# A change to a kernel

A Trainium2 kernel in Tile for eight cores. Each change is traced through the code before it is run; then its result is given, and at the end why.

## The inputs

From the reference program:

~~~python
D_MODEL = 1024
BATCH = 1
SEQ = 512
DEPTH = 2
MIX_WIDTH = D_MODEL
DIFF_HEADS = 4
DIFF_D = D_MODEL // 16
DIFF_DV = 2 * DIFF_D
GLA_HEADS = 4
GLA_DV = D_MODEL // 8
GLA_DK = GLA_DV // 2
GLA_GATE_RANK = 16
GLA_GATE_NORMALIZER = 16.0
GLA_CHUNK = 64
PEER_HEADS = 8
PEER_N_KEYS = 128
PEER_N_EXPERTS = PEER_N_KEYS * PEER_N_KEYS
PEER_D_KEY = 256
PEER_TOPK = 16
PEER_TOKEN_BLOCK = 128
ATTN_Q_BLOCK = 128
RMS_EPS = 1e-6
IN_SIZES = (
    DIFF_HEADS * 2 * DIFF_D,
    DIFF_HEADS * 2 * DIFF_D,
    DIFF_HEADS * DIFF_DV,
    GLA_HEADS * GLA_DK,
    GLA_HEADS * GLA_DK,
    GLA_HEADS * GLA_DV,
    GLA_HEADS * GLA_DV,
    GLA_GATE_RANK,
)
IN_COLS = sum(IN_SIZES)
kernel_name = "hymba_diffattn_gla_peer"
_drawn_inputs = setup_float32
def setup_float32(seed: int = 0) -> dict:
    key = jax.random.key(0)
    ks = jax.random.split(key, 20)
    def nrm(k, shape, scale):
        return jax.random.normal(k, shape, jnp.float32) * scale
    return {
        "x": nrm(ks[0], (BATCH, SEQ, D_MODEL), 1.0),
        "attn_norm_w": 1.0 + nrm(ks[1], (DEPTH, D_MODEL), 0.02),
        "w_in": nrm(ks[2], (DEPTH, D_MODEL, IN_COLS), D_MODEL ** -0.5),
        "diff_q_norm_w": 1.0 + nrm(ks[3], (DEPTH, DIFF_D), 0.02),
        "diff_k_norm_w": 1.0 + nrm(ks[4], (DEPTH, DIFF_D), 0.02),
        "lambda_q1": nrm(ks[5], (DEPTH, DIFF_D), 0.1),
        "lambda_k1": nrm(ks[6], (DEPTH, DIFF_D), 0.1),
        "lambda_q2": nrm(ks[7], (DEPTH, DIFF_D), 0.1),
        "lambda_k2": nrm(ks[8], (DEPTH, DIFF_D), 0.1),
        "diff_out_norm_w": 1.0 + nrm(ks[9], (DEPTH, DIFF_DV), 0.02),
        "gla_gate_w2": nrm(ks[10], (DEPTH, GLA_GATE_RANK, GLA_HEADS * GLA_DK), GLA_GATE_RANK ** -0.5),
        "gla_gate_b": nrm(ks[11], (DEPTH, GLA_HEADS * GLA_DK), 0.01),
        "gla_out_norm_w": 1.0 + nrm(ks[12], (DEPTH, GLA_DV), 0.02),
        "w_out": nrm(ks[13], (DEPTH, MIX_WIDTH, D_MODEL), MIX_WIDTH ** -0.5),
        "ffn_norm_w": 1.0 + nrm(ks[14], (DEPTH, D_MODEL), 0.02),
        "peer_w_q": nrm(ks[15], (DEPTH, D_MODEL, PEER_HEADS * PEER_D_KEY), D_MODEL ** -0.5),
        "peer_sub_keys": nrm(ks[16], (DEPTH, PEER_HEADS, 2, PEER_N_KEYS, PEER_D_KEY // 2),
                             (PEER_D_KEY // 2) ** -0.5),
        "peer_u": nrm(ks[17], (DEPTH, PEER_N_EXPERTS, D_MODEL), D_MODEL ** -0.5),
        "peer_v": nrm(ks[18], (DEPTH, PEER_N_EXPERTS, D_MODEL), PEER_HEADS ** -0.5),
    }
def setup_float32(seed=0):
    import zlib
    import numpy as np
    out = dict(_drawn_inputs(seed))
    spreads = {}
    factors = {'gla_gate_b': 4.12}
    for name, (base, spread) in spreads.items():
        noise = np.random.default_rng([zlib.crc32(name.encode()), seed]).standard_normal(out[name].shape)
        drawn = base * np.exp(spread * noise) if base else spread * noise
        out[name] = __import__('jax').numpy.asarray(drawn.astype(out[name].dtype))
    for name, factor in factors.items():
        out[name] = (out[name] * factor).astype(out[name].dtype)
    return out
def setup_inputs():
    return {k: jnp.asarray(v).astype(jnp.bfloat16) for k, v in setup_float32(0).items()}
~~~

## The kernel

This version passes the check below. Parts that the changes do not touch are left out, as marked.

~~~python
import math
import ml_dtypes
import numpy as np
import concourse.bass as bass
from concourse import mybir
F32 = mybir.dt.float32
BF = mybir.dt.bfloat16
HF = mybir.dt.float16
I32 = mybir.dt.int32
ALU = mybir.AluOpType
AF = mybir.ActivationFunctionType
AX = mybir.AxisListType
GROUPS = [list(range(8))]
EPS = 1e-6
NEG = -30000.0
AXES = ("core_a", "core_b", "hbm")
def input_shard_spec():
    return {
        "x": (None, AXES, None),
        "peer_u": (None, AXES, None),
        "peer_v": (None, AXES, None),
    }
class Region:
    def __init__(self, pool, base, size):
        self.pool, self.base, self.size, self.cur = pool, base, size, 0
    def t(self, shape, dtype, name):
        n = int(np.prod(shape[1:])) * mybir.dt.size(dtype)
        n = (n + 31) // 32 * 32
        off = self.cur
        self.cur += n
        assert self.cur <= self.size, (name, self.cur, self.size)
        return self.pool.tile(list(shape), dtype, name=name, tag=name, offset=self.base + off)
    def reset(self):
        self.cur = 0
# ... lines 35 to 37 left out
    same = (p[:, None] // 64) == (f[None, :] // 64)
    pt, ft = p[:, None] % 64, f[None, :] % 64
    cf = np.zeros((128, 392), np.float32)
# ... lines 41 to 59 left out
def kernel(tc, ins, outs):
# ... lines 61 to 64 left out
    V, S, P, T = nc.vector, nc.scalar, nc.gpsimd, nc.tensor
    with tc.sbuf_pool(name="sb", bufs=1) as sb, tc.psum_pool(name="ps", bufs=1) as pp:
        W0, X0, U0, V0, ST0, SK0, H0, M0 = 0, 49408, 98560, 131328, 164096, 172288, 176384, 184576
        misc = Region(sb, M0, 212800 - M0)
        vreg = Region(sb, V0, 32768)
        wreg = Region(sb, W0, 49408)
        cnt = [0]
        def bank(name, dt=F32, n=512):
            cnt[0] += 1
            return pp.tile([128, n], dt, name=f"{name}_{cnt[0]}", tag="b", bufs=6)
        def trbank():
            cnt[0] += 1
            return pp.tile([128, 1024], BF, name=f"tr_{cnt[0]}", tag="tr", bufs=2)
        cf = misc.t([128, 392], F32, "cf")
# ... lines 79 to 84 left out
        maskadd = misc.t([128, 512], HF, "maskadd")
        ident, dbase, iota, glam = cb[:, 0:128], cb[:, 128:192], cb[:, 192:320], cb[:, 320:448]
        ident32 = cf[:, 264:392]
# ... lines 88 to 90 left out
        hT = misc.t([128, 8, 64], HF, "hT")
        vecT = misc.t([128, 40], F32, "vecT")
        wbc = misc.t([128, 4, 128], BF, "wbc")
        w2a = misc.t([17, 2, 256], BF, "w2a")
        lrT = misc.t([17, 64], HF, "lrT")
        coef = misc.t([128, 2], F32, "coef")
        qkw = misc.t([128, 2], F32, "qkw")
        qblk = misc.t([128, 4, 128], HF, "qblk")
        qd32 = misc.t([128, 2, 128], F32, "qd32")
        qd16 = misc.t([128, 2, 128], HF, "qd16")
        ablk = misc.t([128, 2, 128], HF, "ablk")
        kdblk = misc.t([128, 2, 128], HF, "kdblk")
        pblk = misc.t([128, 2, 8, 128], HF, "pblk")
        xw = misc.t([128, 8, 64], F32, "xw")
        sq = misc.t([128, 512], BF, "sq")
        rstd = misc.t([128, 64], F32, "rstd")
        xb = misc.t([128, 4, 128], BF, "xb")
        nwt = misc.t([128, 4, 64], F32, "nwt")
        def rsqrt(y, x, scale, z=0):
            n = y.shape[-1]
            a, t = nwt[:, 2 * z, 0:n], nwt[:, 2 * z + 1, 0:n]
            V.tensor_scalar(a, x, scale, EPS, ALU.mult, ALU.add)
            V.tensor_scalar(y.bitcast(I32), a.bitcast(I32), -0.5, 1597463007.0, ALU.mult, ALU.add)
            for _ in range(2):
                V.tensor_tensor(t, y, y, ALU.mult)
                V.scalar_tensor_tensor(t, t, -0.5, a, ALU.mult, ALU.mult)
                V.scalar_tensor_tensor(y, t, 1.5, y, ALU.add, ALU.mult)
        queue = []
        SYNC = mybir.DependencyInfo(mybir.DependencyClass.Sync, mybir.DependencyReason.DATA)
        NOSYNC = mybir.DependencyInfo(mybir.DependencyClass.NoSync, mybir.DependencyReason.DATA)
        def load(out, in_, after=None):
            i = nc.sync.dma_start(out=out, in_=in_)
            n = int(np.prod(out.shape)) * 2
            left = 1300000 - n
            for j, m in reversed(queue):
                left -= m
                if left < 0:
                    tc.add_manual_dep(i.ins, j.ins.name, SYNC, reason="bounded loads")
                    break
            if after is not None:
                tc.add_manual_dep(i.ins, after.ins.name, SYNC, reason="load after")
            queue.append((i, n))
        def follow(i, j):
            tc.add_manual_dep(i.ins, j.ins.name, NOSYNC, reason="order")
# ... lines 135 to 157 left out
        def load_w_in(l, after=None):
            w = sb.tile([128, 8, 1536], BF, name=f"w_a{l}", tag=f"w_a{l}", offset=W0)
            w2 = sb.tile([128, 8, 1552], BF, name=f"w_b{l}", tag=f"w_b{l}", offset=W0 + 24576)
            w_in[l] = w, w2
            for t, a, b in ((w, 0, 1536), (w2, 1536, 3088)):
                for k in range(8):
                    load(t[:, k, :], ins["w_in"][l, k * 128 : (k + 1) * 128, a:b], after)
        def load_w_o(l, ks=range(0, 8, 2), after=None):
            if w_o[l] is None:
                w_o[l] = sb.tile([128, 8, 1024], BF, name=f"w_o{l}", tag=f"w_o{l}", offset=X0 + 32768)
            w = w_o[l]
            for k in ks:
                load(w[:, k : k + 2, :], ins["w_out"][l, k * 128 : (k + 2) * 128, :].rearrange("(a p) c -> p a c", p=128), after)
        def load_w_q(l, after=None):
            w = sb.tile([128, 8, 2048], BF, name=f"w_q{l}", tag=f"w_q{l}", offset=X0)
            w_q[l] = w
            for k in range(8):
                load(w[:, k, :], ins["peer_w_q"][l, k * 128 : (k + 1) * 128, :], after)
        def load_v(l, after=None):
            w = sb.tile([128, 16, 1024], BF, name=f"v{l}", tag=f"v{l}", offset=V0)
            v_t[l] = w
            for k in range(0, 16, 2):
                load(w[:, k : k + 2, :], ins["peer_v"][l, k * 128 : (k + 2) * 128, :].rearrange("(a p) c -> p a c", p=128), after)
        sks = [None, None]
        us = [None, None]
        def load_sk(l):
            sks[l] = []
            for half in range(2):
                st = sb.tile([128, 8, 128], BF, name=f"skn{l}{half}", tag=f"skn{l}{half}", offset=ST0 + half * 2048)
                load(st[:], ins["peer_sub_keys"][l, half * 4 : half * 4 + 4].rearrange("h c k d -> k (h c) d"))
                sks[l].append(st)
        def tr_sk(l, after):
            t = sb.tile([128, 16, 128], BF, name=f"skT{l}", tag=f"skT{l}", offset=SK0)
            skT[l] = t
            for half in range(2):
                ps = trbank()
                for i in range(8):
                    follow(T.transpose(ps[:, i * 128 : (i + 1) * 128], sks[l][half][:, i, :], idb[:]), after)
                S.copy(t[:, half * 8 : half * 8 + 8, :].rearrange("p a b -> p (a b)"), ps[:])
        def load_u(l, after=None):
            us[l] = [sb.tile([128, 1024], BF, name=f"un{l}{b}", tag=f"un{l}{b}", offset=U0 + b * 2048) for b in range(16)]
            for b in range(16):
                load(us[l][b][:], ins["peer_u"][l, b * 128 : (b + 1) * 128, :], after)
        def tr_u(l, bs, after, wide=False, act_only=False):
            for b in bs:
                ps = bank("trw", BF, 1024) if wide else trbank()
                for i in range(8):
                    j = T.transpose(ps[:, i * 128 : (i + 1) * 128], us[l][b][:, i * 128 : (i + 1) * 128], idb[:])
                    if after is not None:
                        follow(j, after)
                dst, src = us[l][b][:], ps[:]
                if b % 2 == 0 and not act_only:
                    V.tensor_copy(dst, src)
                else:
                    S.copy(dst, src)
# ... lines 213 to 227 left out
        for z in (qd32, qd16, qblk, ablk, kdblk, pblk):
            P.memset(z[:], 0.0)
        ps = bank("vec")
# ... lines 231 to 233 left out
        ps = trbank()
# ... lines 235 to 241 left out
        def lam_init(l):
            return 0.8 - 0.6 * math.exp(-0.3 * l)
        anchors = {}
        def norm_piece(wcol, q, ps):
            xs = xT[:, q * 2 : q * 2 + 2, :]
            V.tensor_tensor(xw[:, q * 2 : q * 2 + 2, :], xs, vecT[:, wcol + q * 2 : wcol + q * 2 + 2].unsqueeze(2).broadcast_to([128, 2, 64]), ALU.mult)
            anchors["sq"] = S.activation(sq[:, q * 128 : q * 128 + 128], xs.rearrange("p a b -> p (a b)"), AF.Square)
            for k in range(2 * q, 2 * q + 2):
                T.matmul(ps[:, 0:64], ones, sq[:, k * 64 : (k + 1) * 64], start=(k == 0), stop=(k == 7))
        def norm_end(ps):
            rsqrt(rstd[:], ps[:, 0:64], 1.0 / 1024)
            for q in range(2):
                V.tensor_tensor(hT[:, q * 4 : q * 4 + 4, :], xw[:, q * 4 : q * 4 + 4, :], rstd[:].unsqueeze(1).broadcast_to([128, 4, 64]), ALU.mult)
        def norm(wcol):
            V.tensor_tensor(xw[:], xT[:], vecT[:, wcol : wcol + 8].unsqueeze(2).broadcast_to([128, 8, 64]), ALU.mult)
            anchors["sq"] = S.activation(sq[:], xT[:].rearrange("p a b -> p (a b)"), AF.Square)
            ps = bank("nrm")
            for k in range(8):
                T.matmul(ps[:, 0:64], ones, sq[:, k * 64 : (k + 1) * 64], start=(k == 0), stop=(k == 7))
            norm_end(ps)
        def attention(l, after_tp, after_pay):
            vreg.reset()
            L = f"_{l}"
            w, w2 = w_in[l]
            kv = vreg.t([128, 8, 512], HF, "kv" + L)
            Uf = vreg.t([128, 8, 130], F32, "U" + L)
            U = Uf[:].bitcast(HF)
            pay = vreg.t([128, 512], HF, "pay" + L)
            payuf = vreg.t([128, 130], F32, "payu" + L)
            payu = payuf[:].bitcast(HF)
            sqf = vreg.t([128, 512], F32, "sqf" + L)
            qkn = vreg.t([128, 512], HF, "qkn" + L)
            vg = vreg.t([128, 2, 128], HF, "vg" + L)
            gE = vreg.t([128, 384], F32, "gE" + L)
            gt = vreg.t([128, 1, 128], F32, "gt" + L)
            qdn = vreg.t([128, 128], F32, "qdn" + L)
            kin = vreg.t([128, 128], F32, "kin" + L)
            kiT = vreg.t([128, 128], F32, "kiT" + L)
            sg = vreg.t([128, 2, 256], F32, "sg" + L)
            gs = vreg.t([128, 256], F32, "gs" + L)
# ... lines 282 to 289 left out
            qs = sb.tile([128, 8, 2, 128], HF, name="qs" + L, tag="qs" + L, offset=W0 + 32768)
            V.memset(st[:, 60:62], 0.0)
            bD, bL, bG = bank("ipd"), bank("ipl"), bank("ipg")
            bQ, bO = (pp.tile([128, 512], F32, name=n + L, tag="tr", bufs=2) for n in ("ipq", "ipo"))
            hs = [slice(h * 64, h * 64 + 64) for h in range(2)]
            tp = bank("tp", HF, 1024)
            def qk_norm(a, src):
                c_ = slice(a * 256, a * 256 + 256)
                o = 8 * a
                S.activation(sqf[:, c_], src, AF.Square)
                V.tensor_reduce(st[:, o : o + 4], sqf[:, c_].rearrange("p (g d) -> p g d", g=4), AX.X, ALU.add)
                rsqrt(st[:, o + 4 : o + 8], st[:, o : o + 4], 1.0 / 64, a)
                V.tensor_tensor(qkn[:, c_].rearrange("p (g d) -> p g d", g=4), src.rearrange("p (g d) -> p g d", g=4),
                                st[:, o + 4 : o + 8].unsqueeze(2).broadcast_to([128, 4, 64]), ALU.mult)
                for i in (2 * a, 2 * a + 1):
                    T.transpose(tp[:, i * 128 : (i + 1) * 128], qkn[:, i * 128 : (i + 1) * 128], ident)
            for k in range(8):
                for h in range(2):
                    T.matmul(bD[hs[h], :].rearrange("p (a c) -> p a c", a=2), hT[:, k, :],
                             w[:, k, 512:1536].rearrange("p (a c) -> p a c", a=2)[:, :, h * 256 : h * 256 + 256], start=(k == 0), stop=(k == 7))
            qk_norm(1, bD[:, 0:256])
            S.copy(pay[:, 256:512], bD[:, 256:512])
            S.copy(pay[:, 0:256], tp[:, 256:512])
            for k in range(8):
                for h in range(2):
                    T.matmul(bQ[hs[h], 0:256], hT[:, k, :], w[:, k, h * 256 : h * 256 + 256], start=(k == 0), stop=(k == 7))
            qk_norm(0, bQ[:, 0:256])
            for m in range(2):
                s_ = slice(m * 64, m * 64 + 64)
                V.tensor_scalar(qblk[s_, :, m * 64 : m * 64 + 64], tp[s_, 0:256].rearrange("p (g t) -> p g t", g=4), qkw[s_, l : l + 1], None, ALU.mult)
            for k in range(8):
                T.matmul(bL[0:16, 0:64], w2[:, k, 1536:1552], hT[:, k, :], start=(k == 0), stop=(k == 7))
# ... lines 322 to 325 left out
            V.tensor_copy(lrT[0:16, :], bL[0:16, 0:64])
            g1 = bank("g1")
            for h in range(2):
                T.matmul(g1[h * 64 : h * 64 + 64, 0:128], lrT[:, :], w2a[:, l, h * 128 : h * 128 + 128], start=True, stop=True)
            follow(S.activation(st[:, 60:61], st[:, 61:62], AF.Softplus), anchors["sq"])
            S.activation(gt[:, 0], g1[:, 0:128], AF.Softplus, scale=-1.0)
            S.activation(st[:, 62:63], gt[:, 0, 0:1], AF.Exp, scale=-1.0)
            g = gt[:, 0]
            g2 = bank("g2")
            T.matmul(g2[:, 0:128], cf[:, 0:128], g, start=True, stop=True)
            T.matmul(g2[:, 128:256], cf[:, 128:256], g, start=True, stop=True)
            T.matmul(g2[:, 256:258], g, cf[:, 256:258], start=True, stop=True)
            S.activation(gE[:, 0:256], g2[:, 0:256], AF.Exp)
            i_ge = S.activation(gE[:, 256:384], g2[:, 0:128], AF.Exp, scale=-1.0)
            V.tensor_copy(payuf[:, 128:130], g2[:, 256:258])
            gk = bG[:, 0:128]
            V.tensor_copy(vg[:].rearrange("p a b -> p (a b)"), bG[:, 128:384])
            for h in range(2):
                V.tensor_tensor(kdblk[hs[h], h, :], gk[hs[h], :], gE[hs[h], 128:256], ALU.mult)
            ub = bank("ub")
            for h in range(2):
                for p in range(2):
                    T.matmul(ub[p * 64 : p * 64 + 64, h * 128 : h * 128 + 128], kdblk[:, h, p * 64 : p * 64 + 64], vg[:, p, :], start=True, stop=True)
            V.tensor_copy(payu[:, 0:256], ub[:, 0:256])
            with tc.collective(replica_groups=GROUPS, shared_outs=[kv[:], Uf[:]], sems=2) as cc:
                inc1 = cc.remote_dma_broadcast_einops(kv[:], pay[:], remote_sem=cc.sems[0], repeat="R p f -> S p R f")
                inc2 = cc.remote_dma_broadcast_einops(Uf[:], payuf[:], remote_sem=cc.sems[1], repeat="R p f -> S p R f")
                cc.wait_inc(cc.sems[0], inc1, acquire=[kv[:]])
                cc.wait_inc(cc.sems[1], inc2, acquire=[Uf[:]])
            for k in range(8):
                for h in range(2):
                    T.matmul(bO[hs[h], 256:384], hT[:, k, :], w2[:, k, h * 128 : h * 128 + 128], start=(k == 0), stop=(k == 7))
            for k in range(8):
                for h in range(2):
                    anchors["post"] = T.matmul(bO[hs[h], 0:256], hT[:, k, :], w2[:, k, 1024 + h * 256 : 1280 + h * 256], start=(k == 0), stop=(k == 7))
            V.tensor_tensor(kin[:], gk, gE[:, 256:384], ALU.mult)
            i_qd = V.scalar_tensor_tensor(qdn[:], bO[:, 256:384], 0.125, gE[:, 0:128], ALU.mult, ALU.mult)
            if after_pay is not None:
                after_pay(i_qd)
            tg = bank("tg")
            T.transpose(tg[:, 0:128], qdn[:], ident32)
            T.transpose(tg[:, 128:256], kin[:], ident32)
            for p in range(2):
                s_ = slice(p * 64, p * 64 + 64)
                V.tensor_copy(qd32[s_, :, p * 64 : p * 64 + 64], tg[s_, 0:128].rearrange("p (h i) -> p h i", h=2))
                S.copy(qd16[s_, :, p * 64 : p * 64 + 64], tg[s_, 0:128].rearrange("p (h i) -> p h i", h=2))
            V.tensor_copy(kiT[:], tg[:, 128:256])
            at = bank("at")
            for h in range(2):
                T.matmul(at[h * 64 : h * 64 + 64, 0:128], kiT[:, h * 64 : h * 64 + 64], qd32[:, h, :], start=True, stop=True)
            for h in range(2):
                s_ = slice(h * 64, h * 64 + 64)
                V.tensor_tensor(ablk[s_, :, h * 64 : h * 64 + 64], at[s_, 0:128].rearrange("p (a i) -> p a i", a=2), glam[s_, :].rearrange("p (a i) -> p a i", a=2), ALU.mult)
            og = bank("og")
            for p in range(2):
                T.matmul(og[:, p * 128 : (p + 1) * 128], ablk[:, p, :], vg[:, p, :], start=(p == 0), stop=False)
            go = bO[:, 0:256]
            follow(S.activation(sg[:, 0], go, AF.Tanh, scale=0.5), i_ge)
            V.scalar_tensor_tensor(sg[:, 1], sg[:, 0], 1.0, go, ALU.add, ALU.mult)
            V.tensor_tensor(gs[:].rearrange("p (a e) -> p a e", a=2), sg[:, 1].rearrange("p (a e) -> p a e", a=2),
                            wbc[:, 2 + l, :].unsqueeze(1).broadcast_to([128, 2, 128]), ALU.mult)
            bl = Uf[:, :, 128:130].rearrange("p r h -> p h r")
# ... lines 388 to 393 left out
            sc = []
            for i in range(4):
                s_ = bank("sc")
                T.matmul(s_[:], ident, maskadd[:], start=True, stop=False)
                sc.append(s_)
            for i in range(4):
                T.matmul(sc[i][:].rearrange("p (r t) -> p r t", r=8), qblk[:, i, :], kv[:, :, i * 64 : i * 64 + 64], start=False, stop=True)
            for i in range(4):
                V.tensor_reduce(st[:, 16 + i : 17 + i], sc[i][:], AX.X, ALU.max, negate=True)
                S.activation(pr[i][:], sc[i][:], AF.Exp, bias=st[:, 16 + i : 17 + i], accum_out=st[:, 20 + i : 21 + i])
                V.reciprocal(st[:, 24 + i : 25 + i], st[:, 20 + i : 21 + i])
                V.tensor_scalar(dd[i][:], dbase, st[:, 24 + i : 25 + i], coef[:, l : l + 1], ALU.mult, ALU.mult)
            def gla_inter(after):
                for h in range(2):
                    follow(V.tensor_tensor(qs[:, :, h, :].rearrange("p m (a c) -> p m a c", c=2), qd16[:, h, :].rearrange("p (a c) -> p a c", c=2).unsqueeze(1).broadcast_to([128, 8, 64, 2]),
                                           cd[:, h, :, :].unsqueeze(2).broadcast_to([128, 8, 64, 2]), ALU.mult), after)
                for m in range(8):
                    for p in range(2):
                        for h in range(2):
                            T.matmul(og[h * 64 : h * 64 + 64, p * 128 : (p + 1) * 128], qs[:, m, h, p * 64 : p * 64 + 64],
                                     U[:, m, h * 128 : 128 + h * 128], start=False, stop=(m == 7 and p == 1))
            od = bank("od")
            for p in range(2):
                ap = bank("aT")
                apv = ap[:].rearrange("p (r q) -> p r q", r=8)
                for r in range(8):
                    for h in range(2):
                        i = p * 2 + h
                        T.matmul(apv[h * 64 : h * 64 + 64, r, :], pr[i][:, r * 64 : r * 64 + 64], dd[i][:], start=True, stop=True)
                i_pb = V.tensor_copy(pblk[0:64, p, :, 0:64], apv[0:64])
                S.copy(pblk[64:128, p, :, 64:128], apv[64:128])
                for r in range(8):
                    T.matmul(od[:, p * 128 : (p + 1) * 128], pblk[:, p, r, :], kv[:, r, 256 + p * 128 : 384 + p * 128], start=(r == 0), stop=(r == 7))
                if p == 0:
                    gla_inter(i_pb)
            xf = xT[:].rearrange("p a b -> p (a b)")
            for i, o in ((0, og), (1, od)):
                for p in range(2):
                    S.activation(sqs[:], o[:, p * 128 : (p + 1) * 128], AF.Square, accum_out=st[:, 32 + i * 4 + p : 33 + i * 4 + p])
                rsqrt(st[:, 34 + i * 4 : 36 + i * 4], st[:, 32 + i * 4 : 34 + i * 4], 1.0 / 128, i)
                sgm = 1 - i
                for p in range(2):
                    gate = gs[:, p * 128 : (p + 1) * 128] if i == 0 else wbc[:, l, :]
                    V.scalar_tensor_tensor(mix[:, sgm * 2 + p, :], o[:, p * 128 : (p + 1) * 128], st[:, 34 + i * 4 + p : 35 + i * 4 + p], gate, ALU.mult, ALU.mult)
# ... lines 438 to 461 left out
        def peer(l, after_se, after_g, pre_u, last):
            L = f"_{l}"
# ... lines 464 to 466 left out
            hall = sb.tile([128, 8, 8, 64], HF, name="hall" + L, tag="hall" + L, offset=H0)
            act = sb.tile([128, 16, 512], HF, name="act" + L, tag="act" + L, offset=X0)
            grecv = sb.tile([128, 4, 8, 256], HF, name="gr" + L, tag="gr" + L, offset=X0 + 16384)
            gsend = sb.tile([128, 4, 8, 256], HF, name="gsd" + L, tag="gsd" + L, offset=X0 + 32768)
            ysend = sb.tile([128, 4, 8, 128], HF, name="ysd" + L, tag="ysd" + L, offset=X0 + 16384)
            yrecv = sb.tile([128, 4, 8, 128], HF, name="yr" + L, tag="yr" + L, offset=X0 + 24576)
# ... lines 473 to 488 left out
            with tc.collective(replica_groups=GROUPS, shared_outs=[hall[:]], sems=1) as cc:
                inc = cc.remote_dma_broadcast_einops(hall[:].rearrange("p r k t -> p r (k t)"), hT[:].rearrange("p k t -> p (k t)"),
                                                     remote_sem=cc.sems[0], repeat="R p f -> S p R f")
                cc.wait_inc(cc.sems[0], inc, acquire=[hall[:]])
            for half in range(2):
                pq = bank("pq")
# ... lines 495 to 523 left out
            for a0, na, nb in ((0, 1, 16), (1, 1, 8), (2, 1, 5), (3, 1, 4), (4, 1, 3), (5, 3, 2), (8, 8, 1)):
                n = na * nb
                for dst, src, op in ((cand, mv, ALU.add), (code, iv, ALU.bitwise_or)):
                    d = dst[:, :, off : off + n]
                    A_, B_ = src[:, :, 0, a0 : a0 + na], src[:, :, 1, 0:nb]
# ... lines 529 to 569 left out
            with tc.collective(replica_groups=GROUPS, shared_outs=[grecv[:]], sems=4) as cc:
                for q in range(4):
# ... lines 572 to 583 left out
                    inc = cc.remote_dma_broadcast_einops(grecv[:, q], gsend[:, q], remote_sem=cc.sems[q], rearrange="R p S f -> S p R f")
                    cc.wait_inc(cc.sems[q], inc, acquire=[grecv[:, q]])
            for e in range(16):
                pre_u(e)
                pu = pp.tile([128, 512], F32, name=f"pu{l}_{e}", tag="tr", bufs=2)
# ... lines 589 to 596 left out
            nps = pp.tile([128, 512], F32, name=f"nps{l}", tag="tr", bufs=2) if not last else None
            def finish(q, after):
                pz = bank("pz")
                for r in range(8):
# ... lines 601 to 613 left out
            if last:
                yo = sb.tile([128, 4, 128], BF, name="yo", tag="yo", offset=H0)
                yall = sb.tile([128, 4, 8, 128], BF, name="yall", tag="yall", offset=W0)
            with tc.collective(replica_groups=GROUPS, shared_outs=[yrecv[:]] + ([yall[:]] if last else []), sems=8 if last else 4) as cc:
                def out_piece(q, after):
                    finish(q, after)
                    if last:
                        cc.remote_dma_broadcast_einops(yall[:, q], yo[:, q, :], remote_sem=cc.sems[4 + q], repeat="R p f -> S p R f")
                    else:
                        norm_piece((l + 1) * 16, q, nps)
                for q in range(4):
# ... lines 625 to 639 left out
                    if q > 0:
                        cc.wait_inc(cc.sems[q - 1], inc, acquire=[yrecv[:, q - 1]])
                        out_piece(q - 1, i_d0)
                cc.wait_inc(cc.sems[3], inc, acquire=[yrecv[:, 3]])
                out_piece(3, None)
                if last:
                    for q in range(4):
                        cc.wait_inc(cc.sems[4 + q], 16, acquire=[yall[:, q]])
            if last:
                for q in range(4):
# ... lines 650 to 663 left out
        load_w_o(0, [0, 2])
        def after_pay0(i):
            load_w_o(0, [4, 6], i)
            load_w_q(0)
            load_sk(0)
            load_u(0)
        norm(0)
        i_po = attention(0, None, after_pay0)
        tr_sk(0, i_po)
        tr_u(0, range(16), i_po)
        def after_g0(i):
            load_sk(1)
            load_w_in(1, i)
            load_u(1)
            load_w_o(1)
        peer(0, lambda i: load_v(0, i), after_g0, lambda e: None, False)
        tr_u(1, range(6), anchors[0], wide=True, act_only=True)
        i_po = attention(1, lambda i: tr_u(1, range(6, 12), i, wide=True), lambda i: load_w_q(1, i))
        tr_sk(1, i_po)
        tr_u(1, range(12, 16), i_po, act_only=True)
        peer(1, lambda i: load_v(1, i), lambda i: None, lambda e: None, True)
~~~

## The check

Each version is built for the chip and then run in the instruction-level simulator with its race detector on. The run must end, and the outputs must be finite and agree with the reference within bounds. A version can fail by a data race, a semaphore race, a deadlock, NaN or inf, wrong values, a read of memory that it has not written, or a refusal by the build. The simulator fills memory that was never written with NaN and refuses most reads of bytes that still belong to an earlier tile. Tile gives a tile its slot at its first write; tiles of one tag take their slots in the order in which the code first writes them, while other ready work may be reordered; a deadlock over slots is found when the kernel is built.

## Change 1, to the kernel above

~~~diff
--- before.py
+++ after.py
@@ -96,8 +96,8 @@
         coef = misc.t([128, 2], F32, "coef")
         qkw = misc.t([128, 2], F32, "qkw")
         qblk = misc.t([128, 4, 128], HF, "qblk")
-        qd32 = misc.t([128, 2, 128], F32, "qd32")
-        qd16 = misc.t([128, 2, 128], HF, "qd16")
+        qd32 = misc.t([128, 128], F32, "qd32")
+        qd16 = misc.t([128, 128], HF, "qd16")
         ablk = misc.t([128, 2, 128], HF, "ablk")
         kdblk = misc.t([128, 2, 128], HF, "kdblk")
         pblk = misc.t([128, 2, 8, 128], HF, "pblk")
@@ -105,16 +105,22 @@
         sq = misc.t([128, 512], BF, "sq")
         rstd = misc.t([128, 64], F32, "rstd")
         xb = misc.t([128, 4, 128], BF, "xb")
-        nwt = misc.t([128, 4, 64], F32, "nwt")
-        def rsqrt(y, x, scale, z=0):
+        nwt = misc.t([128, 2, 64], F32, "nwt")
+        nw2 = misc.t([128, 2, 16], F32, "nw2")
+        blk1 = misc.t([128, 128], BF, "blk1")
+        V.memset(blk1[:], 0.0)
+        for h in range(2):
+            V.memset(blk1[h * 64 : h * 64 + 64, h * 64 : h * 64 + 64], 1.0)
+        RB, RC, RS = -3.3344031459193815, 4.997372951929578, 7.0914054661253605
+        def rsqrt(y, x, scale, tmp):
             n = y.shape[-1]
-            a, t = nwt[:, 2 * z, 0:n], nwt[:, 2 * z + 1, 0:n]
-            V.tensor_scalar(a, x, scale, EPS, ALU.mult, ALU.add)
+            a, t = tmp[:, 0, 0:n], tmp[:, 1, 0:n]
+            V.tensor_scalar(a, x, scale * RS, EPS * RS, ALU.mult, ALU.add)
             V.tensor_scalar(y.bitcast(I32), a.bitcast(I32), -0.5, 1597463007.0, ALU.mult, ALU.add)
-            for _ in range(2):
-                V.tensor_tensor(t, y, y, ALU.mult)
-                V.scalar_tensor_tensor(t, t, -0.5, a, ALU.mult, ALU.mult)
-                V.scalar_tensor_tensor(y, t, 1.5, y, ALU.add, ALU.mult)
+            V.tensor_tensor(t, y, y, ALU.mult)
+            V.tensor_tensor(t, t, a, ALU.mult)
+            V.scalar_tensor_tensor(t, t, RB, t, ALU.add, ALU.mult)
+            return V.scalar_tensor_tensor(y, t, RC, y, ALU.add, ALU.mult)
         queue = []
         SYNC = mybir.DependencyInfo(mybir.DependencyClass.Sync, mybir.DependencyReason.DATA)
         NOSYNC = mybir.DependencyInfo(mybir.DependencyClass.NoSync, mybir.DependencyReason.DATA)
@@ -225,7 +231,7 @@
         V.memset(rst[:, 8:9], 0.0)
         for h in range(2):
             V.tensor_copy(pf2[:, h * 8 : h * 8 + 8], pf[:])
-        for z in (qd32, qd16, qblk, ablk, kdblk, pblk):
+        for z in (qblk, ablk, kdblk, pblk):
             P.memset(z[:], 0.0)
         ps = bank("vec")
         T.matmul(ps[:, 0:40], rows[:, :], ident[0:40, 0:40], start=True, stop=True)
@@ -249,7 +255,7 @@
             for k in range(2 * q, 2 * q + 2):
                 T.matmul(ps[:, 0:64], ones, sq[:, k * 64 : (k + 1) * 64], start=(k == 0), stop=(k == 7))
         def norm_end(ps):
-            rsqrt(rstd[:], ps[:, 0:64], 1.0 / 1024)
+            rsqrt(rstd[:], ps[:, 0:64], 1.0 / 1024, nwt)
             for q in range(2):
                 V.tensor_tensor(hT[:, q * 4 : q * 4 + 4, :], xw[:, q * 4 : q * 4 + 4, :], rstd[:].unsqueeze(1).broadcast_to([128, 4, 64]), ALU.mult)
         def norm(wcol):
@@ -259,25 +265,23 @@
             for k in range(8):
                 T.matmul(ps[:, 0:64], ones, sq[:, k * 64 : (k + 1) * 64], start=(k == 0), stop=(k == 7))
             norm_end(ps)
-        def attention(l, after_tp, after_pay):
+        def attention(l, after_tp, after_pay, fill):
             vreg.reset()
             L = f"_{l}"
             w, w2 = w_in[l]
-            kv = vreg.t([128, 8, 512], HF, "kv" + L)
-            Uf = vreg.t([128, 8, 130], F32, "U" + L)
-            U = Uf[:].bitcast(HF)
-            pay = vreg.t([128, 512], HF, "pay" + L)
-            payuf = vreg.t([128, 130], F32, "payu" + L)
-            payu = payuf[:].bitcast(HF)
-            sqf = vreg.t([128, 512], F32, "sqf" + L)
-            qkn = vreg.t([128, 512], HF, "qkn" + L)
+            kT = vreg.t([128, 8, 256], HF, "kT" + L)
+            vU = vreg.t([128, 8, 258], F32, "vU" + L)
+            vUh = vU[:].bitcast(HF)
+            payk = vreg.t([128, 256], HF, "payk" + L)
+            payv = vreg.t([128, 258], F32, "payv" + L)
+            payh = payv[:].bitcast(HF)
+            sqb = vreg.t([128, 512], BF, "sqb" + L)
+            nk = vreg.t([128, 3, 256], F32, "nk" + L)
             vg = vreg.t([128, 2, 128], HF, "vg" + L)
             gE = vreg.t([128, 384], F32, "gE" + L)
-            gt = vreg.t([128, 1, 128], F32, "gt" + L)
-            qdn = vreg.t([128, 128], F32, "qdn" + L)
-            kin = vreg.t([128, 128], F32, "kin" + L)
+            gt = vreg.t([128, 128], F32, "gt" + L)
             kiT = vreg.t([128, 128], F32, "kiT" + L)
-            sg = vreg.t([128, 2, 256], F32, "sg" + L)
+            sg = nk[:, 0:2, :]
             gs = vreg.t([128, 256], F32, "gs" + L)
             pr = [vreg.t([128, 512], HF, f"pr{i}" + L) for i in range(4)]
             dd = [vreg.t([128, 64], HF, f"dd{i}" + L) for i in range(4)]
@@ -287,131 +291,122 @@
             cm = vreg.t([128, 6, 16], F32, "cm" + L)
             cd = vreg.t([128, 2, 8, 2], HF, "cd" + L)
             sqs = vreg.t([128, 128], F32, "sqs" + L)
-            qs = sb.tile([128, 8, 2, 128], HF, name="qs" + L, tag="qs" + L, offset=W0 + 32768)
+            qs = sb.tile([128, 8, 2, 64], HF, name="qs" + L, tag="qs" + L, offset=W0)
             V.memset(st[:, 60:62], 0.0)
-            bD, bL, bG = bank("ipd"), bank("ipl"), bank("ipg")
-            bQ, bO = (pp.tile([128, 512], F32, name=n + L, tag="tr", bufs=2) for n in ("ipq", "ipo"))
             hs = [slice(h * 64, h * 64 + 64) for h in range(2)]
-            tp = bank("tp", HF, 1024)
-            def qk_norm(a, src):
+            kq, ss = bank("kq"), bank("ss")
+            for a, base in ((0, 512), (1, 0)):
+                for i in range(4):
+                    c = base + ((i % 2) * 2 + i // 2) * 128
+                    for k in range(8):
+                        T.matmul(kq[:, a * 256 + i * 64 : a * 256 + i * 64 + 64], w[:, k, c : c + 128], hT[:, k, :], start=(k == 0), stop=(k == 7))
                 c_ = slice(a * 256, a * 256 + 256)
-                o = 8 * a
-                S.activation(sqf[:, c_], src, AF.Square)
-                V.tensor_reduce(st[:, o : o + 4], sqf[:, c_].rearrange("p (g d) -> p g d", g=4), AX.X, ALU.add)
-                rsqrt(st[:, o + 4 : o + 8], st[:, o : o + 4], 1.0 / 64, a)
-                V.tensor_tensor(qkn[:, c_].rearrange("p (g d) -> p g d", g=4), src.rearrange("p (g d) -> p g d", g=4),
-                                st[:, o + 4 : o + 8].unsqueeze(2).broadcast_to([128, 4, 64]), ALU.mult)
-                for i in (2 * a, 2 * a + 1):
-                    T.transpose(tp[:, i * 128 : (i + 1) * 128], qkn[:, i * 128 : (i + 1) * 128], ident)
+                S.activation(sqb[:, c_], kq[:, c_], AF.Square)
+                T.matmul(ss[:, c_], blk1[:], sqb[:, c_], start=True, stop=True)
+                rsqrt(nk[:, 2, :], ss[:, c_], 1.0 / 64, nk)
+                if a == 0:
+                    V.tensor_tensor(payk[:], kq[:, c_], nk[:, 2, :], ALU.mult)
+                else:
+                    for m in range(2):
+                        s_ = hs[m]
+                        V.scalar_tensor_tensor(qblk[s_, :, m * 64 : m * 64 + 64], kq[s_, c_].rearrange("p (g t) -> p g t", g=4), qkw[s_, l : l + 1],
+                                               nk[s_, 2, :].rearrange("p (g t) -> p g t", g=4), ALU.mult, ALU.mult)
+            bV, bG, gg = bank("bV"), bank("bG"), bank("gg")
             for k in range(8):
                 for h in range(2):
-                    T.matmul(bD[hs[h], :].rearrange("p (a c) -> p a c", a=2), hT[:, k, :],
-                             w[:, k, 512:1536].rearrange("p (a c) -> p a c", a=2)[:, :, h * 256 : h * 256 + 256], start=(k == 0), stop=(k == 7))
-            qk_norm(1, bD[:, 0:256])
-            S.copy(pay[:, 256:512], bD[:, 256:512])
-            S.copy(pay[:, 0:256], tp[:, 256:512])
+                    T.matmul(bV[hs[h], 0:256], hT[:, k, :], w[:, k, 1024 + h * 256 : 1280 + h * 256], start=(k == 0), stop=(k == 7))
+            S.copy(payh[:, 0:256], bV[:, 0:256])
             for k in range(8):
-                for h in range(2):
-                    T.matmul(bQ[hs[h], 0:256], hT[:, k, :], w[:, k, h * 256 : h * 256 + 256], start=(k == 0), stop=(k == 7))
-            qk_norm(0, bQ[:, 0:256])
-            for m in range(2):
-                s_ = slice(m * 64, m * 64 + 64)
-                V.tensor_scalar(qblk[s_, :, m * 64 : m * 64 + 64], tp[s_, 0:256].rearrange("p (g t) -> p g t", g=4), qkw[s_, l : l + 1], None, ALU.mult)
+                T.matmul(bV[0:16, 256:320], w2[:, k, 1536:1552], hT[:, k, :], start=(k == 0), stop=(k == 7))
+            S.copy(lrT[0:16, :], bV[0:16, 256:320])
+            for h in range(2):
+                T.matmul(gg[hs[h], 0:128], lrT[:, :], w2a[:, l, h * 128 : h * 128 + 128], start=True, stop=True)
+            follow(S.activation(st[:, 60:61], st[:, 61:62], AF.Softplus), anchors["sq"])
+            S.activation(gt[:], gg[:, 0:128], AF.Softplus, scale=-1.0)
+            S.activation(st[:, 62:63], gt[:, 0:1], AF.Exp, scale=-1.0)
             for k in range(8):
-                T.matmul(bL[0:16, 0:64], w2[:, k, 1536:1552], hT[:, k, :], start=(k == 0), stop=(k == 7))
                 for h in range(2):
                     T.matmul(bG[hs[h], 0:128], hT[:, k, :], w2[:, k, 256 + h * 128 : 384 + h * 128], start=(k == 0), stop=False)
                 for h in range(2):
                     T.matmul(bG[hs[h], 128:384], hT[:, k, :], w2[:, k, 512 + h * 256 : 768 + h * 256], start=False, stop=(k == 7))
-            V.tensor_copy(lrT[0:16, :], bL[0:16, 0:64])
-            g1 = bank("g1")
-            for h in range(2):
-                T.matmul(g1[h * 64 : h * 64 + 64, 0:128], lrT[:, :], w2a[:, l, h * 128 : h * 128 + 128], start=True, stop=True)
-            follow(S.activation(st[:, 60:61], st[:, 61:62], AF.Softplus), anchors["sq"])
-            S.activation(gt[:, 0], g1[:, 0:128], AF.Softplus, scale=-1.0)
-            S.activation(st[:, 62:63], gt[:, 0, 0:1], AF.Exp, scale=-1.0)
-            g = gt[:, 0]
-            g2 = bank("g2")
-            T.matmul(g2[:, 0:128], cf[:, 0:128], g, start=True, stop=True)
-            T.matmul(g2[:, 128:256], cf[:, 128:256], g, start=True, stop=True)
-            T.matmul(g2[:, 256:258], g, cf[:, 256:258], start=True, stop=True)
-            S.activation(gE[:, 0:256], g2[:, 0:256], AF.Exp)
-            i_ge = S.activation(gE[:, 256:384], g2[:, 0:128], AF.Exp, scale=-1.0)
-            V.tensor_copy(payuf[:, 128:130], g2[:, 256:258])
-            gk = bG[:, 0:128]
+            T.matmul(gg[:, 256:384], cf[:, 128:256], gt[:], start=True, stop=True)
+            T.matmul(gg[:, 384:386], gt[:], cf[:, 256:258], start=True, stop=True)
+            T.matmul(gg[:, 128:256], gt[:], cf[:, 0:128], start=True, stop=True)
+            S.activation(gE[:, 0:128], gg[:, 256:384], AF.Exp)
             V.tensor_copy(vg[:].rearrange("p a b -> p (a b)"), bG[:, 128:384])
             for h in range(2):
-                V.tensor_tensor(kdblk[hs[h], h, :], gk[hs[h], :], gE[hs[h], 128:256], ALU.mult)
+                V.tensor_tensor(kdblk[hs[h], h, :], bG[hs[h], 0:128], gE[hs[h], 0:128], ALU.mult)
+            V.tensor_copy(payv[:, 256:258], gg[:, 384:386])
             ub = bank("ub")
             for h in range(2):
                 for p in range(2):
-                    T.matmul(ub[p * 64 : p * 64 + 64, h * 128 : h * 128 + 128], kdblk[:, h, p * 64 : p * 64 + 64], vg[:, p, :], start=True, stop=True)
-            V.tensor_copy(payu[:, 0:256], ub[:, 0:256])
-            with tc.collective(replica_groups=GROUPS, shared_outs=[kv[:], Uf[:]], sems=2) as cc:
-                inc1 = cc.remote_dma_broadcast_einops(kv[:], pay[:], remote_sem=cc.sems[0], repeat="R p f -> S p R f")
-                inc2 = cc.remote_dma_broadcast_einops(Uf[:], payuf[:], remote_sem=cc.sems[1], repeat="R p f -> S p R f")
-                cc.wait_inc(cc.sems[0], inc1, acquire=[kv[:]])
-                cc.wait_inc(cc.sems[1], inc2, acquire=[Uf[:]])
-            for k in range(8):
+                    T.matmul(ub[hs[p], h * 128 : h * 128 + 128], kdblk[:, h, p * 64 : p * 64 + 64], vg[:, p, :], start=True, stop=True)
+            i_pay = V.tensor_copy(payh[:, 256:512], ub[:, 0:256])
+            with tc.collective(replica_groups=GROUPS, shared_outs=[kT[:], vU[:]], sems=2) as cc:
+                inc1 = cc.remote_dma_broadcast_einops(kT[:], payk[:], remote_sem=cc.sems[0], repeat="R p f -> S p R f")
+                inc2 = cc.remote_dma_broadcast_einops(vU[:], payv[:], remote_sem=cc.sems[1], repeat="R p f -> S p R f")
+                cc.wait_inc(cc.sems[0], inc1, acquire=[kT[:]])
+                cc.wait_inc(cc.sems[1], inc2, acquire=[vU[:]])
+            sc = []
+            for i in range(4):
+                s_ = bank("sc")
+                T.matmul(s_[:], ident, maskadd[:], start=True, stop=False)
+                sc.append(s_)
+            for i in range(4):
+                i_sc = T.matmul(sc[i][:].rearrange("p (r t) -> p r t", r=8), qblk[:, i, :], kT[:, :, i * 64 : i * 64 + 64], start=False, stop=True)
+            for i in range(4):
+                V.tensor_reduce(st[:, 16 + i : 17 + i], sc[i][:], AX.X, ALU.max, negate=True)
+                i_ex = S.activation(pr[i][:], sc[i][:], AF.Exp, bias=st[:, 16 + i : 17 + i], accum_out=st[:, 20 + i : 21 + i])
+                V.reciprocal(st[:, 24 + i : 25 + i], st[:, 20 + i : 21 + i])
+                V.tensor_scalar(dd[i][:], dbase, st[:, 24 + i : 25 + i], coef[:, l : l + 1], ALU.mult, ALU.mult)
+            after_pay(i_pay)
+            bT = pp.tile([128, 512], F32, name="bT" + L, tag="tr", bufs=2)
+            bO = pp.tile([128, 512], F32, name="bO" + L, tag="tr", bufs=2)
+            S.activation(gE[:, 128:256], gg[:, 128:256], AF.Exp)
+            S.activation(gE[:, 256:384], gg[:, 128:256], AF.Exp, scale=-1.0)
+            for n, c in ((0, 0), (1, 256)):
                 for h in range(2):
-                    T.matmul(bO[hs[h], 256:384], hT[:, k, :], w2[:, k, h * 128 : h * 128 + 128], start=(k == 0), stop=(k == 7))
-            for k in range(8):
-                for h in range(2):
-                    anchors["post"] = T.matmul(bO[hs[h], 0:256], hT[:, k, :], w2[:, k, 1024 + h * 256 : 1280 + h * 256], start=(k == 0), stop=(k == 7))
-            V.tensor_tensor(kin[:], gk, gE[:, 256:384], ALU.mult)
-            i_qd = V.scalar_tensor_tensor(qdn[:], bO[:, 256:384], 0.125, gE[:, 0:128], ALU.mult, ALU.mult)
-            if after_pay is not None:
-                after_pay(i_qd)
-            tg = bank("tg")
-            T.transpose(tg[:, 0:128], qdn[:], ident32)
-            T.transpose(tg[:, 128:256], kin[:], ident32)
-            for p in range(2):
-                s_ = slice(p * 64, p * 64 + 64)
-                V.tensor_copy(qd32[s_, :, p * 64 : p * 64 + 64], tg[s_, 0:128].rearrange("p (h i) -> p h i", h=2))
-                S.copy(qd16[s_, :, p * 64 : p * 64 + 64], tg[s_, 0:128].rearrange("p (h i) -> p h i", h=2))
-            V.tensor_copy(kiT[:], tg[:, 128:256])
+                    for k in range(8):
+                        T.matmul(bT[:, n * 128 + h * 64 : n * 128 + h * 64 + 64], w2[:, k, c + h * 128 : c + h * 128 + 128], hT[:, k, :], start=(k == 0), stop=(k == 7))
+            V.scalar_tensor_tensor(qd32[:], bT[:, 0:128], 0.125, gE[:, 128:256], ALU.mult, ALU.mult)
+            V.tensor_tensor(kiT[:], bT[:, 128:256], gE[:, 256:384], ALU.mult)
+            S.copy(qd16[:], qd32[:])
             at = bank("at")
             for h in range(2):
-                T.matmul(at[h * 64 : h * 64 + 64, 0:128], kiT[:, h * 64 : h * 64 + 64], qd32[:, h, :], start=True, stop=True)
+                for p in range(2):
+                    T.matmul(at[hs[h], p * 64 : p * 64 + 64], kiT[hs[p], hs[h]], qd32[hs[p], hs[h]], start=True, stop=True)
             for h in range(2):
-                s_ = slice(h * 64, h * 64 + 64)
+                s_ = hs[h]
                 V.tensor_tensor(ablk[s_, :, h * 64 : h * 64 + 64], at[s_, 0:128].rearrange("p (a i) -> p a i", a=2), glam[s_, :].rearrange("p (a i) -> p a i", a=2), ALU.mult)
             og = bank("og")
             for p in range(2):
                 T.matmul(og[:, p * 128 : (p + 1) * 128], ablk[:, p, :], vg[:, p, :], start=(p == 0), stop=False)
+            for k in range(8):
+                for h in range(2):
+                    i_go = T.matmul(bO[hs[h], 0:256], hT[:, k, :], w2[:, k, 1024 + h * 256 : 1280 + h * 256], start=(k == 0), stop=(k == 7))
+                    follow(i_go, i_sc)
+            anchors["post"] = i_go
             go = bO[:, 0:256]
-            follow(S.activation(sg[:, 0], go, AF.Tanh, scale=0.5), i_ge)
-            V.scalar_tensor_tensor(sg[:, 1], sg[:, 0], 1.0, go, ALU.add, ALU.mult)
-            V.tensor_tensor(gs[:].rearrange("p (a e) -> p a e", a=2), sg[:, 1].rearrange("p (a e) -> p a e", a=2),
+            S.activation(sg[:, 0, :], go, AF.Tanh, scale=0.5)
+            V.scalar_tensor_tensor(sg[:, 1, :], sg[:, 0, :], 1.0, go, ALU.add, ALU.mult)
+            V.tensor_tensor(gs[:].rearrange("p (a e) -> p a e", a=2), sg[:, 1, :].rearrange("p (a e) -> p a e", a=2),
                             wbc[:, 2 + l, :].unsqueeze(1).broadcast_to([128, 2, 128]), ALU.mult)
-            bl = Uf[:, :, 128:130].rearrange("p r h -> p h r")
+            bl = vU[:, :, 256:258].rearrange("p r h -> p h r")
             bm, cs, c2, c3 = (cm[:, n, :].rearrange("p (h r) -> p h r", h=2) for n in range(4))
             V.tensor_tensor(bm, bl, pf[:].unsqueeze(1).broadcast_to([128, 2, 8]), ALU.mult)
             V.tensor_tensor_scan(cm[:, 1, :], rst[:], cm[:, 0, :], 0.0, ALU.mult, ALU.add)
             V.tensor_tensor(c2, cs, cs[:, :, 7:8].broadcast_to([128, 2, 8]), ALU.subtract)
             S.activation(c3, c2, AF.Exp, scale=-1.0)
             V.tensor_tensor(cd[:].rearrange("p h r c -> p (h r) c"), cm[:, 3, :].unsqueeze(2).broadcast_to([128, 16, 2]), pf2[:].unsqueeze(2).broadcast_to([128, 16, 2]), ALU.mult)
-            sc = []
-            for i in range(4):
-                s_ = bank("sc")
-                T.matmul(s_[:], ident, maskadd[:], start=True, stop=False)
-                sc.append(s_)
-            for i in range(4):
-                T.matmul(sc[i][:].rearrange("p (r t) -> p r t", r=8), qblk[:, i, :], kv[:, :, i * 64 : i * 64 + 64], start=False, stop=True)
-            for i in range(4):
-                V.tensor_reduce(st[:, 16 + i : 17 + i], sc[i][:], AX.X, ALU.max, negate=True)
-                S.activation(pr[i][:], sc[i][:], AF.Exp, bias=st[:, 16 + i : 17 + i], accum_out=st[:, 20 + i : 21 + i])
-                V.reciprocal(st[:, 24 + i : 25 + i], st[:, 20 + i : 21 + i])
-                V.tensor_scalar(dd[i][:], dbase, st[:, 24 + i : 25 + i], coef[:, l : l + 1], ALU.mult, ALU.mult)
-            def gla_inter(after):
+            def gla_inter():
                 for h in range(2):
-                    follow(V.tensor_tensor(qs[:, :, h, :].rearrange("p m (a c) -> p m a c", c=2), qd16[:, h, :].rearrange("p (a c) -> p a c", c=2).unsqueeze(1).broadcast_to([128, 8, 64, 2]),
-                                           cd[:, h, :, :].unsqueeze(2).broadcast_to([128, 8, 64, 2]), ALU.mult), after)
+                    V.tensor_tensor(qs[:, :, h, :].rearrange("p m (a c) -> p m a c", c=2), qd16[:, hs[h]].rearrange("p (a c) -> p a c", c=2).unsqueeze(1).broadcast_to([128, 8, 32, 2]),
+                                    cd[:, h, :, :].unsqueeze(2).broadcast_to([128, 8, 32, 2]), ALU.mult)
                 for m in range(8):
                     for p in range(2):
                         for h in range(2):
-                            T.matmul(og[h * 64 : h * 64 + 64, p * 128 : (p + 1) * 128], qs[:, m, h, p * 64 : p * 64 + 64],
-                                     U[:, m, h * 128 : 128 + h * 128], start=False, stop=(m == 7 and p == 1))
+                            T.matmul(og[hs[h], p * 128 : (p + 1) * 128], qs[hs[p], m, h, :],
+                                     vUh[hs[p], m, 256 + h * 128 : 384 + h * 128], start=False, stop=(m == 7 and p == 1))
             od = bank("od")
             for p in range(2):
                 ap = bank("aT")
@@ -419,18 +414,19 @@
                 for r in range(8):
                     for h in range(2):
                         i = p * 2 + h
-                        T.matmul(apv[h * 64 : h * 64 + 64, r, :], pr[i][:, r * 64 : r * 64 + 64], dd[i][:], start=True, stop=True)
-                i_pb = V.tensor_copy(pblk[0:64, p, :, 0:64], apv[0:64])
+                        T.matmul(apv[hs[h], r, :], pr[i][:, r * 64 : r * 64 + 64], dd[i][:], start=True, stop=True)
+                V.tensor_copy(pblk[0:64, p, :, 0:64], apv[0:64])
                 S.copy(pblk[64:128, p, :, 64:128], apv[64:128])
+                if p == 0:
+                    gla_inter()
+            for p in range(2):
                 for r in range(8):
-                    T.matmul(od[:, p * 128 : (p + 1) * 128], pblk[:, p, r, :], kv[:, r, 256 + p * 128 : 384 + p * 128], start=(r == 0), stop=(r == 7))
-                if p == 0:
-                    gla_inter(i_pb)
+                    T.matmul(od[:, p * 128 : (p + 1) * 128], pblk[:, p, r, :], vUh[:, r, p * 128 : 128 + p * 128], start=(r == 0), stop=(r == 7))
             xf = xT[:].rearrange("p a b -> p (a b)")
             for i, o in ((0, og), (1, od)):
                 for p in range(2):
                     S.activation(sqs[:], o[:, p * 128 : (p + 1) * 128], AF.Square, accum_out=st[:, 32 + i * 4 + p : 33 + i * 4 + p])
-                rsqrt(st[:, 34 + i * 4 : 36 + i * 4], st[:, 32 + i * 4 : 34 + i * 4], 1.0 / 128, i)
+                rsqrt(st[:, 34 + i * 4 : 36 + i * 4], st[:, 32 + i * 4 : 34 + i * 4], 1.0 / 128, nw2)
                 sgm = 1 - i
                 for p in range(2):
                     gate = gs[:, p * 128 : (p + 1) * 128] if i == 0 else wbc[:, l, :]
@@ -668,17 +664,17 @@
             load_sk(0)
             load_u(0)
         norm(0)
-        i_po = attention(0, None, after_pay0)
+        i_po = attention(0, None, after_pay0, None)
         tr_sk(0, i_po)
         tr_u(0, range(16), i_po)
         def after_g0(i):
-            load_sk(1)
             load_w_in(1, i)
             load_u(1)
+            load_sk(1)
             load_w_o(1)
         peer(0, lambda i: load_v(0, i), after_g0, lambda e: None, False)
-        tr_u(1, range(6), anchors[0], wide=True, act_only=True)
-        i_po = attention(1, lambda i: tr_u(1, range(6, 12), i, wide=True), lambda i: load_w_q(1, i))
+        tr_u(1, range(4), anchors[0], act_only=True)
+        i_po = attention(1, lambda i: tr_u(1, range(4, 12), i, wide=True), lambda i: load_w_q(1, i), None)
         tr_sk(1, i_po)
         tr_u(1, range(12, 16), i_po, act_only=True)
         peer(1, lambda i: load_v(1, i), lambda i: None, lambda e: None, True)
~~~

### Trace

1. The diff in order.
   - `qd32`, `qd16` become [128,128] and leave the zeroing list.
   - `nwt` halves. `nw2` and `blk1` are new, with Vector memsets.
   - `rsqrt` becomes one tuned step on a passed scratch.
   - `attention` gets kT/vU/payk/payv, with `sg` aliased onto `nk`.
   - `qs` becomes [128,8,2,64] at W0.
   - Q and K are projected feature-major into `kq`, with sums in `ss`. bV, bG, gg, ub follow (tag "b"), then sc, then bT and bO (tag "tr").
   - `at` and `gla_inter` use 64-partition operands.
   - The od matmuls move out of the aT loop.
   - The load order in `after_g0` and the `tr_u` ranges for layer 1 change.

2. Space. misc: qd32 −512, qd16 −256, nwt −512, nw2 +128, blk1 +256 bytes, so it shrinks. vreg through kiT and sg was 8192+4160+1024+544+2048+1024+512+1536+4·512+2048 = 23136. It is now 4096+8256+512+1056+1024+3072+512+1536+512+512 = 21088. Both fit.

3. `rsqrt`. With a = RS·(x·scale+eps) and w = a·y², the result is y·(w²+RB·w+RC). At w = 1 the factor is 2.66297, and sqrt(7.0914) is 2.66298. The first derivative of sqrt(w)·(w²+RB·w+RC) at 1 is 1.3315−1.3344, near 0; the second is −0.666−1.334+2, near 0. The remaining error is cubic in the seed's error, hence small. Scratch widths: nwt 64 with n=64, nk 256 with n=256, nw2 16 with n=2. `nk[:, 2, :]` is y, apart from planes 0 and 1. Closed.

4. Does the feature order of `kq` match the old transposes? The old `tp` block held feature chunk i of half h at column i·128+h·64, from weight column h·256+i·128. New i = 0,1,2,3 gives c offsets 0, 256, 128, 384, which is the same block order 2·chunk+h. `blk1` sums each 64-feature half, so the norm stays per 64. Each of the eight groups in `kq` finishes k=7 before the next start, so a cleared bit never meets an open group. Same.

5. `qblk`: the inputs are `kq` in PSUM and `nk` in SBUF, on the same partitions as `qkw[s_]`. One tensor input is from PSUM, which is legal. payk is alike.

6. The payload. `payv` of 258 floats is 516 halves: 0:256 V, 256:512 U, floats 256:258 the decay sums. Writers: S.copy from bV, V.tensor_copy from `ub`, V.tensor_copy from `gg[:, 384:386]`. Readers: `vUh[:, r, p*128 : 128+p*128]` reaches 256; `256 + h*128 : 384 + h*128` reaches 512; `vU[:, :, 256:258]` is the decay. All bytes are written before the broadcast.

7. Banks. `gg` has its 17-row matmuls first; the K=128 ones need `gt`, which ACT reads from `gg`, so they come later. bV's second group starts after the V group has ended; it clears bits, not data. For slots of "b": kq, ss, bV, bG, gg, ub fill six. sc0..sc3 take released ones: kq, ss, bV and bG need only work traced earlier. `gg` is released after the three ACT reads that `gE` needs, none of which wait on a later bank. at, og, od and the aT tiles follow released ub, gg and sc tiles. In "tr", bT and bO follow short transposes and `nps`. No cycle is found. The tail and `after_tp`'s call are in left-out lines.

8. `qs` at W0 occupies 2048 bytes inside `w_a`. The last reads of `w` are the bV matmuls, traced before; Tile orders the overlap. The old place lay in `w_b`, which bO still reads. Closed.

9. Transposed gates. `gg[:, 128:256]` is gt.T @ cf[:, 0:128], that is [(pair,d),(half,token)]. bT columns n·128+h·64 give the same layout, so `qd32` and `kiT` equal the old transposes of qdn and kin. Values match.

10. Without the zero-padded block form of `qd32`, what row tiles do the score matmuls use? `T.matmul(at[hs[h], p * 64 : p * 64 + 64], kiT[hs[p], hs[h]], qd32[hs[p], hs[h]], start=True, stop=True)`.
    - h=0,p=0: operands from partitions 0..63, output partitions 0..63, columns 0..63.
    - h=0,p=1: operands from 64..127, so row tile 64; same output partitions 0..63, columns 64..127 of the same bank.
    - h=1 repeats this on output partitions 64..127.

    Old operands spanned 128 rows, with the other half zeroed, so all matmuls had one row tile.

11. Does anything order p=0 against p=1? They write disjoint columns and neither reads the other's result. No other engine acts between them, and both are on the TensorE queue. The Trainium skill's PSUM page says different row tiles cannot access one PSUM bank at the same time, that software must synchronise them, and that two such writes of one tiling mode into one bank × quadrant raise the collision error. Its TensorE page says small-K matmuls in distinct row groups run concurrently, starting about 4 ns apart. Matmuls completing in program order does not keep their writes from overlapping. Tile gives two TensorE instructions queue order only and leaves this case to the author; its page says to give each row tile its own PSUM tile. Here both share `at`. Disjoint columns do not help, since the conflict is per bank and quadrant. The suspicion stands.

12. `gla_inter` repeats it: `qs[hs[p], m, h, :]` with `vUh[hs[p], m, ...]` into `og[hs[h], p*128 : ...]`. For m=0: p=0,h=0 and p=0,h=1 are row tile 0; p=1,h=0 is row tile 64, on partitions 0..63 of the same bank og. m=4 and m=7 alternate alike: 32 matmuls, no semaphore between. `ablk` matmuls before them use all 128 rows and set the bits, so accumulation itself is right.

13. `qs` indices: the view is [128,8,32,2]; `qd16[:, hs[h]]` folds to [128,32,2]; `cd[:, h]` broadcasts to [128,8,32,2]. Shapes agree, with all operands at partition 0.

14. Loads: `load_sk(1)` after `load_u(1)` still precedes `tr_sk(1)`; bounded-load dependencies point only to earlier loads. The `tr_u` ranges 0–3, 4–11, 12–15 cover all sixteen blocks once. Closed.

15. Weighing. Layout, space, slots and numerics hold in the printed lines. The fault is unordered writes of row tiles 0 and 64 into one bank × quadrant, first in `at` of layer 0, then in `og`. No line between them makes the second wait, so it is present on every schedule. The forecast is a PSUM bank conflict reported by the race check. The remaining doubt is whether the simulator reports TensorE against TensorE.

Verdict before the run: it fails with a data race (chance of passing: 20 in 100).

### Result

The version failed with a data race.

~~~text
concourse.bass_interp.WorkerRaceCondition: Worker process crashed during simulation: 1 (exit code 1), 2 (exit code 1), 3 (exit code 1), 4 (exit code 1), 5 (exit code 1), 6 (exit code 1), 7 (exit code 1), 8 (exit code 1)
Worker 1 raised bass_rust.PsumBankConflict: PSUM bank conflict (core 0): PE WRITE(at_14_556) and the earlier PE WRITE(at_14_556) both use PSUM bank 3, partitions 0-31, and nothing orders them: the earlier instruction is PE instruction #366 and engine PE is only synchronized with PE instructions through #359. PSUM collision: two Tensor Engine matmuls from different row tiles (stationary operands at SBUF partitions 0 and 64, tiling mode 64x64) write the same PSUM bank quadrant (partitions 0-63 and 0-63) without ordering. The PE array runs different row tiles of one tiling mode concurrently; on t [cut]
Prior Instruction I-557 :  PE Matmult wait:S[DVE_88]>=58 out=[dt.float32@at_14_556_set:[[512, 64], [1, 64]]] in=[dt.float32@qd32_121_set:[[128, 64], [1, 64]], dt.float32@kiT_0_252_set:[[128, 64], [1, 64]]] start_tensor_calc=True stop_tensor_calc=True tile_size=(64, 64) tile_position=(0, 0)  layer=timed_kernel
Current Instruction I-558 :  PE Matmult out=[dt.float32@at_14_556_set+64:[[512, 64], [1, 64]]] in=[dt.float32@qd32_121_set+8192:[[128, 64], [1, 64]], dt.float32@kiT_0_252_set+8192:[[128, 64], [1, 64]]] start_tensor_calc=True stop_tensor_calc=True tile_size=(64, 64) tile_position=(64, 0)  layer=timed_kernel
Prior Instruction Traceback:
File "kernel.py", line 667, in kernel
i_po = attention(0, None, after_pay0, None)
File "kernel.py", line 377, in attention
T.matmul(at[hs[h], p * 64 : p * 64 + 64], kiT[hs[p], hs[h]], qd32[hs[p], hs[h]], start=True, stop=True)
~~~

## Trying a fix

Steps 10 and 11 found this: I-557 at `tile_position=(0, 0)` and I-558 at `(64, 0)` both write `at_14_556` in PSUM bank 3 unordered. Step 12's `og` has the same slip. Here each row tile of the 64-row matmuls gets its own PSUM tile; both places are mended.

~~~diff
--- before.py
+++ after.py
@@ -372,14 +372,15 @@
             V.tensor_tensor(kiT[:], bT[:, 128:256], gE[:, 256:384], ALU.mult)
             S.copy(qd16[:], qd32[:])
-            at = bank("at")
+            at = [bank("at") for _ in range(2)]
             for h in range(2):
                 for p in range(2):
-                    T.matmul(at[hs[h], p * 64 : p * 64 + 64], kiT[hs[p], hs[h]], qd32[hs[p], hs[h]], start=True, stop=True)
+                    T.matmul(at[p][hs[h], p * 64 : p * 64 + 64], kiT[hs[p], hs[h]], qd32[hs[p], hs[h]], start=True, stop=True)
             for h in range(2):
                 s_ = hs[h]
-                V.tensor_tensor(ablk[s_, :, h * 64 : h * 64 + 64], at[s_, 0:128].rearrange("p (a i) -> p a i", a=2), glam[s_, :].rearrange("p (a i) -> p a i", a=2), ALU.mult)
-            og = bank("og")
+                for p in range(2):
+                    V.tensor_tensor(ablk[s_, p, h * 64 : h * 64 + 64], at[p][s_, p * 64 : p * 64 + 64], glam[s_, p * 64 : p * 64 + 64], ALU.mult)
+            og = [bank("og") for _ in range(2)]
             for p in range(2):
-                T.matmul(og[:, p * 128 : (p + 1) * 128], ablk[:, p, :], vg[:, p, :], start=(p == 0), stop=False)
+                T.matmul(og[p][:, p * 128 : (p + 1) * 128], ablk[:, p, :], vg[:, p, :], start=True, stop=False)
             for k in range(8):
                 for h in range(2):
@@ -406,6 +407,6 @@
                     for p in range(2):
                         for h in range(2):
-                            T.matmul(og[hs[h], p * 128 : (p + 1) * 128], qs[hs[p], m, h, :],
-                                     vUh[hs[p], m, 256 + h * 128 : 384 + h * 128], start=False, stop=(m == 7 and p == 1))
+                            T.matmul(og[p][hs[h], p * 128 : (p + 1) * 128], qs[hs[p], m, h, :],
+                                     vUh[hs[p], m, 256 + h * 128 : 384 + h * 128], start=False, stop=(m == 7))
             od = bank("od")
             for p in range(2):
@@ -424,12 +425,12 @@
                     T.matmul(od[:, p * 128 : (p + 1) * 128], pblk[:, p, r, :], vUh[:, r, p * 128 : 128 + p * 128], start=(r == 0), stop=(r == 7))
             xf = xT[:].rearrange("p a b -> p (a b)")
-            for i, o in ((0, og), (1, od)):
+            for i, o in ((0, og), (1, [od, od])):
                 for p in range(2):
-                    S.activation(sqs[:], o[:, p * 128 : (p + 1) * 128], AF.Square, accum_out=st[:, 32 + i * 4 + p : 33 + i * 4 + p])
+                    S.activation(sqs[:], o[p][:, p * 128 : (p + 1) * 128], AF.Square, accum_out=st[:, 32 + i * 4 + p : 33 + i * 4 + p])
                 rsqrt(st[:, 34 + i * 4 : 36 + i * 4], st[:, 32 + i * 4 : 34 + i * 4], 1.0 / 128, nw2)
                 sgm = 1 - i
                 for p in range(2):
                     gate = gs[:, p * 128 : (p + 1) * 128] if i == 0 else wbc[:, l, :]
-                    V.scalar_tensor_tensor(mix[:, sgm * 2 + p, :], o[:, p * 128 : (p + 1) * 128], st[:, 34 + i * 4 + p : 35 + i * 4 + p], gate, ALU.mult, ALU.mult)
+                    V.scalar_tensor_tensor(mix[:, sgm * 2 + p, :], o[p][:, p * 128 : (p + 1) * 128], st[:, 34 + i * 4 + p : 35 + i * 4 + p], gate, ALU.mult, ALU.mult)
                 tm = bank("tm", HF, 1024)
                 for p in range(2):
~~~

Row tiles 0 and 64 now write separate live banks, and each `og` tile opens with its own full-height `start=True`. The new risk is slots of tag "b": four `sc` and two `at` tiles make six, with `gg` and `ub` released first; later two `og`, two `aT` and `od` make five. No cycle shows in printed lines. A fault hidden behind the first, in numerics or in the left-out tail, remains the larger doubt. Chance of passing: 82 in 100.

The patched version passed the check.

The patched version passed the whole check in the simulator; it was not run on a chip. The patch cures the fault at both places: neither `at[p]` nor `og[p]` receives 64-row matmuls from two row tiles. No run tested the `og` part alone. No wait was added and nothing of the change is given up; the cost is one more tile of tag "b" for each pair and four Vector multiplies into `ablk` where there were two, and the build found no deadlock over slots. The printed lines show no third place to mend.

## Why change 1 failed

The rule that decides the case stands on the Trainium skill's PSUM page: different row tiles of one tiling mode may not write one bank × quadrant unordered, and disjoint columns do not help. Before the change, `kiT[:, h * 64 : h * 64 + 64]` with the zero-filled `qd32[:, h, :]`, and `qs` built from the zero-filled `qd16`, spanned all 128 rows. The fault is one that a chip would meet: that page measured error 1004 for such writes at four or more fp32 columns per matmul, and each `at` matmul writes 64.

The trace in hindsight. The forecast of the first run was right, and steps 10 and 11 decided it. Step 1 gives Vector memsets to both `nw2` and `blk1`; the diff memsets only `blk1`, and nothing turned on that. Step 3 has one false figure: "sqrt(7.0914) is 2.66298"; the root is 2.66297, so it matches the factor even better. The result settles step 15's doubt: the simulator does report TensorE against TensorE. Step 12's second fault in `og` was never reported, since the first run stopped at `at` and the patched version had mended both. Step 7's slot finding leaned on left-out lines, as it said; both versions got past the build.

To carry over. When a zero-padded 128-row matmul is split into 64-row matmuls, list each one's start partition in SBUF and its output bank and quadrant. Two row tiles of one tiling mode with only queue order between their writes must not share a bank × quadrant, even at disjoint columns: give each its own PSUM tile, or make the second write wait until the first has completed.
